# A change to a kernel

A Trainium2 kernel in Tile. Each change is traced through the code before it is run; then its result is given, and at the end why.

## The inputs

From the reference program:

~~~python
D_MODEL = 2048
BATCH = 1
SEQ = 256
DEPTH = 2
CHUNK = 64
Q_BLOCK = 128
N_MIXERS = 2
N_A = (DEPTH + 1) // 2
N_B = DEPTH // 2
SB_HEADS = 16
SB_HEAD_DIM = D_MODEL // SB_HEADS
SB_IN = 3 * SB_HEADS * SB_HEAD_DIM
DSA_HEADS = 16
DSA_KV_HEADS = 4
DSA_GROUP = DSA_HEADS // DSA_KV_HEADS
DSA_HEAD_DIM = D_MODEL // DSA_HEADS
IDX_HEADS = 16
IDX_HEAD_DIM = 64
IDX_TOPK_MAX = 256
DSA_SIZES = (DSA_HEADS * DSA_HEAD_DIM,
             DSA_KV_HEADS * DSA_HEAD_DIM,
             DSA_KV_HEADS * DSA_HEAD_DIM,
             IDX_HEADS * IDX_HEAD_DIM,
             IDX_HEAD_DIM,
             IDX_HEADS)
DSA_IN = sum(DSA_SIZES)
REL_BUCKETS = 32
REL_MAX_DIST = 128
D_FF = 4 * D_MODEL
RMS_EPS = 1e-6
kernel_name = "hybrid_stickbreak_dsa_streaming_trunk"
_drawn_inputs = setup_inputs
def setup_inputs(seed: int = 0) -> dict:
    key = jax.random.key(seed)
    ks = jax.random.split(key, 13)
    f32 = jnp.float32
    d_in = D_MODEL ** -0.5
    return {
        "x": jax.random.normal(ks[0], (BATCH, SEQ, D_MODEL), f32),
        "norm_mix": 1.0 + 0.02 * jax.random.normal(ks[1], (DEPTH, D_MODEL), f32),
        "w_in_a": jax.random.normal(ks[2], (N_A, D_MODEL, SB_IN), f32) * d_in,
        "w_out_a": jax.random.normal(ks[3], (N_A, SB_HEADS * SB_HEAD_DIM, D_MODEL), f32) * (SB_HEADS * SB_HEAD_DIM) ** -0.5,
        "w_in_b": jax.random.normal(ks[4], (N_B, D_MODEL, DSA_IN), f32) * d_in,
        "w_out_b": jax.random.normal(ks[5], (N_B, DSA_HEADS * DSA_HEAD_DIM, D_MODEL), f32) * (DSA_HEADS * DSA_HEAD_DIM) ** -0.5,
        "q_norm_b": 1.0 + 0.02 * jax.random.normal(ks[6], (N_B, DSA_HEAD_DIM), f32),
        "k_norm_b": 1.0 + 0.02 * jax.random.normal(ks[7], (N_B, DSA_HEAD_DIM), f32),
        "rel_bias": 0.5 * jax.random.normal(ks[8], (DSA_HEADS, REL_BUCKETS), f32),
        "norm_mlp": 1.0 + 0.02 * jax.random.normal(ks[9], (DEPTH, D_MODEL), f32),
        "w_up": jax.random.normal(ks[10], (DEPTH, D_MODEL, D_FF), f32) * d_in,
        "w_down": jax.random.normal(ks[11], (DEPTH, D_FF, D_MODEL), f32) * D_FF ** -0.5,
    }
def setup_inputs(seed=0):
    import zlib
    import numpy as np
    out = dict(_drawn_inputs(seed))
    spreads = {}
    factors = {'q_norm_b': 8.0, 'k_norm_b': 8.0}
    for name, (base, spread) in spreads.items():
        noise = np.random.default_rng([zlib.crc32(name.encode()), seed]).standard_normal(out[name].shape)
        drawn = base * np.exp(spread * noise) if base else spread * noise
        out[name] = __import__('jax').numpy.asarray(drawn.astype(out[name].dtype))
    for name, factor in factors.items():
        out[name] = (out[name] * factor).astype(out[name].dtype)
    return out
~~~

## The kernel

This version passes the check below. Parts that the changes do not touch are left out, as marked.

~~~python
from contextlib import ExitStack
import concourse.bass as bass
import concourse.tile as tile
from concourse import mybir
from concourse.masks import make_identity
from concourse._compat import with_exitstack
F32 = mybir.dt.float32
F32R = mybir.dt.float32r
BF16 = mybir.dt.bfloat16
AF = mybir.ActivationFunctionType
OP = mybir.AluOpType
AX = mybir.AxisListType
PSUM = bass.MemoryType.PSUM
P = 128
D = 2048
S = 256
KT = D // P
HEADS = 16
KV = 4
GRP = HEADS // KV
IDX_D = 64
FF = 4 * D
CHUNK = 64
TOPK = 64
EPS = 1e-6
SCALE = P ** -0.5
NEG = -1e38
TAKEN = -3e38
OFF = -1e30
BUCKET_FROM = list(range(8)) + [8, 12, 16, 23, 32, 46, 64, 91]
REL = 383
STEPS = ((3, 5, 9, 11), (3, 5, 9, 11))
WT = 1024
KB = WT // 512
KA = WT // 256
QB = KT // KB
QA = KT // KA
RAW = 5
LEAD = 2
PINNED = 16
HK = KT // 2
LASTF = 5
SPANS = {24: (11, 6), 32: (15, 8)}
RAWS = {"wraw": RAW, "sraw": 2}
BANK = 128
SHIFT = 8
class Raw:
    def __init__(self, src, a, b, tag="wraw"):
        self.src, self.a, self.b, self.tag, self.last, self.ap = src, a, b, tag, None, None
class Item:
    def __init__(self, raws, a, b, mm, moving=False, source=None):
        self.raws, self.a, self.b, self.mm, self.moving, self.post = raws, a, b, mm, moving, []
        self.source = source or (lambda: raws[0].ap)
def plain(src, a, b, mm, moving=False):
    return Item([Raw(src, a, b)], a, b, mm, moving)
@with_exitstack
def trunk(ctx, tc, x, norm_mix, w_in_a, w_out_a, w_in_b, w_out_b, q_norm_b, k_norm_b, rel_bias,
          norm_mlp, w_up, w_down, out):
    nc = tc.nc
    x, out = x[0], out[0]
    w_in_a, w_out_a, w_in_b, w_out_b = w_in_a[0], w_out_a[0], w_in_b[0], w_out_b[0]
    consts = ctx.enter_context(tc.tile_pool(name="consts", bufs=1))
    wpool = ctx.enter_context(tc.tile_pool(name="wpool", bufs=3))
    tmp = ctx.enter_context(tc.tile_pool(name="tmp", bufs=2))
    accp = ctx.enter_context(tc.tile_pool(name="accp", bufs=3, space=PSUM))
    auxp = ctx.enter_context(tc.tile_pool(name="auxp", bufs=2, space=PSUM))
    drp = ctx.enter_context(tc.tile_pool(name="drp", bufs=1, space=bass.MemoryType.DRAM))
    opening = tc.tile_pool(name="opening", bufs=1, reuse_waits="tile")
    early = opening.__enter__()
    act, dve, pool, pe = nc.scalar, nc.vector, nc.gpsimd, nc.tensor
    pinned = [True]
    def pin(ins):
        if pinned[0]:
            tc.keep_in_program_order(ins)
    def copy(o, i, scale=1.0):
        pin(act.activation(o, i, AF.Copy, scale=scale))
    consts.tile([P, 96], F32, name="pad")
    tmp.tile([P, 24], F32, name="pad", bufs=1)
    graw = early.tile([98, P], F32, name="graw")
    nc.scalar.dma_start(graw[0:32, :], norm_mix.rearrange("l (k p) -> (l k) p", p=P))
    act.preload_act_table_set("natural_log_exp_and_others")
    ident = consts.tile([P, P], F32, name="ident")
    make_identity(nc, ident)
    onesf = early.tile([P, P], F32, name="onesf")
    pool.memset(onesf, 1.0)
    tri = early.tile([P, P], F32R, name="tri")
    trif = early.tile([P, P], F32, name="trif")
    pool.affine_select(out=trif, in_=onesf, pattern=[[-1, P]], compare_op=OP.is_ge, fill=0.0,
                       base=0, channel_multiplier=1)
    dve.tensor_copy(tri, trif)
    ones = early.tile([P, P], F32R, name="ones")
    dve.tensor_copy(ones, onesf)
    xs = consts.tile([P, 2, D], F32, name="xs")
    xT = consts.tile([P, KT, 2, S], F32R, name="xT")
    ss = consts.tile([P, 2, 4], F32, name="ss")
    rs = consts.tile([P, 2], F32, name="rs")
    gains = consts.tile([P, 98], F32, name="gains")
    wide = {}
    def load_x(lo, hi):
        pin(nc.sync.dma_start(xs[:, :, lo:hi], x[:, lo:hi].rearrange("(t p) d -> p t d", p=P)))
    def turn_gains(lo, hi):
        ps = auxp.tile([P, 512], F32, name="aux")
        pin(pe.transpose(ps[:, lo:hi], graw[lo:hi, :], ident[lo:hi, lo:hi]))
        pin(dve.tensor_copy(gains[:, lo:hi], ps[:, lo:hi]))
    def more_gains():
        pin(nc.sync.dma_start(graw[64:96, :], norm_mlp.rearrange("l (k p) -> (l k) p", p=P)))
        pin(nc.sync.dma_start(graw[96:97, :], q_norm_b))
        pin(nc.sync.dma_start(graw[97:98, :], k_norm_b))
    def prep(c, col, squares=True, halves=(0, 1)):
        block = [xs[:, t, c * 512:(c + 1) * 512] for t in range(2)]
        if col >= 64:
            for t in range(2):
                even = tmp.tile([P, 2, S], F32, name="jc").rearrange("p a b -> p (a b)")
                copy(even, block[t], scale=rs[:, t:t + 1])
                block[t] = even
        for h in halves:
            ps = auxp.tile([P, 2, S], F32, name="aux")
            for j in range(2):
                kt = 4 * c + 2 * h + j
                ks = slice((2 * h + j) * P, (2 * h + j + 1) * P)
                for t in range(2):
                    pin(pe.transpose(ps[:, j, t * P:(t + 1) * P], block[t][:, ks], ident))
            for j in range(2):
                kt = 4 * c + 2 * h + j
                g = gains[:, col + kt:col + kt + 1]
                copy(xT[:, kt, 0, :], ps[:, j, :], scale=g)
                pin(dve.scalar_tensor_tensor(xT[:, kt, 1, :], ps[:, j, :], g,
                                             xT[:, kt, 0, :].bitcast(F32), op0=OP.mult,
                                             op1=OP.subtract))
        if squares:
            for t in range(2):
                square(c, t)
    def square(c, t):
        junk = tmp.tile([P, 512], BF16, name="junk", bufs=1)
        pin(act.activation(junk, xs[:, t, c * 512:(c + 1) * 512], AF.Square,
                           accum_out=ss[:, t, c:c + 1]))
    def rsqrt(o, m, n):
        y = tmp.tile([P, 8], F32, name="rs_y")
        z = tmp.tile([P, 8], F32, name="rs_z")
        act.activation(y[:, :n], m, AF.Ln)
        act.activation(y[:, :n], y[:, :n], AF.Exp, scale=-0.5)
        dve.tensor_mul(z[:, :n], y[:, :n], y[:, :n])
        dve.tensor_mul(z[:, :n], z[:, :n], m)
        dve.tensor_scalar(z[:, :n], z[:, :n], -0.5, 1.5, op0=OP.mult, op1=OP.add)
        dve.tensor_mul(o, y[:, :n], z[:, :n])
    def row_scale():
        m = tmp.tile([P, 2], F32, name="rs_m")
        dve.tensor_reduce(m, ss, axis=AX.X, op=OP.add)
        dve.tensor_scalar(m, m, 1.0 / D, EPS, op0=OP.mult, op1=OP.add)
        rsqrt(rs, m, 2)
    def row_scale_wide():
        ps = auxp.tile([P, 512], F32, name="aux")
        for t in range(2):
            pe.transpose(ps[:, t * P:(t + 1) * P], rs[:, t:t + 1].to_broadcast([P, P]), ident)
        dve.tensor_copy(wide["RS"], ps[:, :S])
    accs = {}
    def rows(w, r0, nr, c0, ncol):
        return w[r0:r0 + nr, c0:c0 + ncol].rearrange("(a p) c -> p a c", p=P)
    def tokens_out(items, key, w, r0, c0, lhs, q, done, n=KT, apart=False):
        def mm(wh, wl):
            if q == 0 and apart:
                accs[key] = [auxp.tile([P, 512], F32, name="aux") for _ in range(2)]
            elif q == 0:
                acc = accp.tile([P, 2, 512], F32, name="acc")
                accs[key] = [acc[:, t, :] for t in range(2)]
            acc = accs[key]
            for t in range(2):
                for j in range(KB):
                    k = KB * q + j
                    ts = slice(t * P, (t + 1) * P)
                    pin(pe.matmul(acc[t], lhs(k, 0, ts), wh[:, j, :], start=(k == 0), stop=False))
                    pin(pe.matmul(acc[t], lhs(k, 0, ts), wl[:, j, :], start=False, stop=False))
                    pin(pe.matmul(acc[t], lhs(k, 1, ts), wh[:, j, :], start=False,
                                  stop=(k == n - 1)))
        it = plain(rows(w, r0 + KB * P * q, KB * P, c0, 512), KB, 512, mm, True)
        if q == n // KB - 1:
            it.post.append(lambda: done(accs.pop(key)))
        items.append(it)
    def of(x):
        return lambda k, part, ts: x()[:, k, part, ts]
    def feats_out(items, key, w, c0, q, done):
        def mm(wh, wl):
            if q == 0:
                accs[key] = accp.tile([P, 2, 512], F32, name="acc")
            acc = accs[key]
            for j in range(KA):
                k = KA * q + j
                for m in range(2):
                    ms = slice(m * P, (m + 1) * P)
                    pe.matmul(acc[:, m, :], wh[:, j, ms], xT[:, k, :, :], start=(k == 0), stop=False)
                    pe.matmul(acc[:, m, 0:S], wl[:, j, ms], xT[:, k, 0, :], start=False,
                              stop=(k == KT - 1))
        it = plain(rows(w, KA * P * q, KA * P, c0, 256), KA, 256, mm)
        if q == QA - 1:
            it.post.append(lambda: done(accs.pop(key)))
        items.append(it)
    def joined(acc):
        c = tmp.tile([P, 2, S], F32, name="jc")
        u = tmp.tile([P, 2, S], F32, name="ju")
        copy(c, acc[:, :, S:])
        dve.tensor_add(u, acc[:, :, :S], c)
        return u
    def add_residual(c, next_col, acc, scale=None):
        for t in range(2):
            xc = xs[:, t, c * 512:(c + 1) * 512]
            if scale is None:
                dve.tensor_add(xc, acc[t], xc)
            else:
                dve.scalar_tensor_tensor(xc, acc[t], scale[:, t:t + 1], xc,
                                         op0=OP.mult, op1=OP.add)
        if next_col is not None:
            prep(c, next_col)
    def side_by_side(n, parts, m=2, late=0):
        return ([(g, q) for q in range(parts - late) for g in range(m)]
                + [(g, q) for g in range(m) for q in range(parts - late, parts)]
                + [(g, q) for g in range(m, n) for q in range(parts)])
    def out_proj(items, w, L, next_col, m):
        for g, q in side_by_side(4, QB, m, 2):
            tokens_out(items, ("wo", g), w, 0, 512 * g, of(L), q,
                       lambda acc, g=g: add_residual(g, next_col, acc))
    def mlp(l, next_col):
        sec = {}
        def begin(pl):
            sec["pool"] = pl
            sec["xS"] = pl.tile([P, 4, HK, 2, P], F32R, name="xS", bufs=1)
        def stats():
            back = tmp.tile([P, 2], F32, name="back")
            dve.reciprocal(back, rs)
            row_scale()
            sec["rs2"] = tmp.tile([P, 2], F32, name="rs2")
            dve.tensor_mul(sec["rs2"], rs, back)
            dve.tensor_mul(sec["rs2"], sec["rs2"], sec["rs2"])
        def temp(name="t2", bufs=4):
            return sec["pool"].tile([P, WT], F32, name=name, bufs=bufs)
        def whole(b, half):
            t = sec["a", half] = temp().rearrange("p (k t) -> p k t", k=4)
            ks = slice(HK * half + 4 * b, HK * half + 4 * b + 4)
            dve.tensor_add(t, xT[:, ks, 0, :].bitcast(F32), xT[:, ks, 1, :].bitcast(F32))
        def mixed(b, n):
            a11, a21 = sec["a", 0][:, :, :P], sec["a", 0][:, :, P:]
            a12, a22 = sec["a", 1][:, :, :P], sec["a", 1][:, :, P:]
            if n % 2 == 0:
                sec["d", n // 2] = temp().rearrange("p (n k t) -> p n k t", n=2, k=4)
            d = lambda m: sec["d", m // 2][:, m % 2]
            if n == 0:
                dve.tensor_sub(d(0), a21, a22)
            elif n == 1:
                dve.tensor_sub(d(1), d(0), a11)
            elif n == 2:
                dve.tensor_sub(d(2), a11, a21)
            else:
                dve.tensor_add(d(3), a12, d(1))
        def parted(b, m):
            d, x = sec["d", m], sec["xS"][:, 2 * m:2 * m + 2, 4 * b:4 * b + 4]
            for n in range(2):
                copy(x[:, n, :, 0, :], d[:, n])
            for n in range(2):
                dve.tensor_sub(x[:, n, :, 1, :], d[:, n], x[:, n, :, 0, :].bitcast(F32))
        def forms():
            out = []
            for b in range(2):
                out += [lambda b=b: whole(b, 0), lambda b=b: whole(b, 1)]
                out += [lambda b=b, n=n: mixed(b, n) for n in range(4)]
                out += [lambda b=b: parted(b, 0), lambda b=b: parted(b, 1)]
            return out
        def up_done(h, s, acc):
            u = joined(acc)
            dve.scalar_tensor_tensor(u, u, 0.0, u, op0=OP.max, op1=OP.mult)
            hi = h()[:, 2 * s:2 * s + 2, 0, :]
            copy(hi, u)
            dve.tensor_sub(h()[:, 2 * s:2 * s + 2, 1, :], u, hi.bitcast(F32))
        def h_tile(f, kind):
            if (f, kind) not in sec:
                n = {"hS": HK, "hR": 4}[kind]
                sec[f, kind] = sec["pool"].tile([P, n, 2, S], F32R, name=kind, bufs=2 if kind == "hS" else 1)
            return sec[f, kind]
        def up(f, kind, c0, n, m=0):
            its = []
            for s, q in side_by_side(n, QA, m) if m else [(s, q) for s in range(n) for q in range(QA)]:
                feats_out(its, ("up", f, s), w_up[l], c0 + 256 * s, q,
                          lambda acc, s=s: up_done(lambda: h_tile(f, kind), s, acc))
            return its
        def seven(f, c0):
            g, w = {}, w_up[l]
            quarter = lambda k, t: lambda kt, part: xT[:, HK * k + kt, part, t * P:(t + 1) * P]
            summed = lambda n: lambda kt, part: sec["xS"][:, n, kt, part, :]
            def block(k, n, s, tag):
                return Raw(rows(w, 1024 * k + 256 * s, 256, c0 + 512 * n, 512), KB, 512, tag)
            def item(raws, bank, x, s, source, opens=True):
                def mm(wh, wl):
                    acc = bank()
                    on = dict(skip_group_check=not opens)
                    for j in range(KB):
                        k = KB * s + j
                        pe.matmul(acc, x(k, 0), wh[:, j, :], start=opens and k == 0, stop=False, **on)
                        pe.matmul(acc, x(k, 0), wl[:, j, :], start=False, stop=False, **on)
                        pe.matmul(acc, x(k, 1), wh[:, j, :], start=False, stop=k == HK - 1, **on)
                return Item(raws, KB, 512, mm, True, source)
            def pair(n):
                def bank():
                    if "pair" not in g:
                        g["pair"] = accp.tile([P, 2, 512], F32, name="acc")
                    return g["pair"][:, n, :]
                return bank
            def single(name):
                def bank():
                    if name not in g:
                        g[name] = auxp.tile([P, 512], F32, name="aux")
                    return g[name]
                return bank
            first, second = [], []
            for s in range(HK // KB):
                b11, b12 = block(0, 0, s, "wraw"), block(0, 1, s, "sraw")
                b21, b22 = block(1, 0, s, "sraw"), block(1, 1, s, "sraw")
                def sums(s=s, b11=b11, b12=b12, b22=b22):
                    t = g["t", s] = temp().rearrange("p (a b) -> p a b", a=KB)
                    dve.tensor_add(b11.ap, b11.ap, b12.ap)
                    dve.tensor_add(b12.ap, b12.ap, b22.ap)
                    dve.tensor_add(t, b11.ap, b22.ap)
                    return b12.ap
                def last_sum(s=s, b21=b21):
                    dve.tensor_add(b21.ap, g["t", s], b21.ap)
                    return b21.ap
                first += [item([b11], pair(0), quarter(0, 0), s, lambda b=b11: b.ap),
                          item([b22, b12], single("v"), summed(3), s, lambda b=b22: b.ap),
                          item([], pair(1), summed(2), s, sums),
                          item([], single("z"), summed(0), s, lambda b=b11: b.ap)]
                first[-2].uses = [b11, b12, b22]
                first[-1].uses = [b11]
                second += [item([b21], single("y"), quarter(1, 0), s, lambda b=b21: b.ap),
                           item([], pair(0), summed(1), s, lambda s=s: g["t", s], False),
                           item([], pair(1), quarter(1, 1), s, last_sum, False)]
                second[-1].uses = [b21]
            def se(n):
                if "se" not in g:
                    g["se"] = sec["pool"].tile([P, 3, 512], F32, name="se", bufs=1)
                return g["se"][:, n, :]
            def flat(name):
                return tmp.tile([P, 2, S], F32, name=name).rearrange("p a b -> p (a b)")
            def between():
                copy(se(0), pair(0)())
                g["s5"] = flat("jc")
                copy(g["s5"], g["z"])
            def between2():
                dve.tensor_sub(se(1), g["s5"], pair(1)())
                dve.tensor_add(se(2), g["s5"], g["v"])
            def after():
                g["s2"] = flat("jc")
                copy(g["s2"], pair(0)())
                dve.tensor_sub(se(2), se(2), pair(0)())
                dve.tensor_sub(se(1), se(1), pair(0)())
            def after2():
                dve.tensor_add(g["s2"], pair(1)(), g["s2"])
                dve.tensor_add(se(0), g["y"], se(0))
            def square_up(c):
                dve.scalar_tensor_tensor(c, c, 0.0, c, op0=OP.max, op1=OP.mult)
            def turn(c0, c1, kt):
                h = h_tile(f, "hS")
                ps = auxp.tile([P, 2, S], F32, name="aux")
                for j in range(2):
                    for t, c in enumerate((c0, c1)):
                        cs = slice((kt + j) % 4 * P, ((kt + j) % 4 + 1) * P)
                        pe.transpose(ps[:, j, t * P:(t + 1) * P], c[:, cs], ident)
                hi = h[:, kt:kt + 2, 0, :]
                copy(hi, ps)
                dve.tensor_sub(h[:, kt:kt + 2, 1, :], ps, hi.bitcast(F32))
            ends = [after,
                    lambda: (square_up(se(2)), square_up(se(1))),
                    after2,
                    lambda: turn(se(2), se(1), 4),
                    lambda: (square_up(g["s2"]), square_up(se(0))),
                    lambda: turn(se(2), se(1), 6),
                    lambda: turn(se(0), g["s2"], 0),
                    lambda: turn(se(0), g["s2"], 2)]
            return first, second, [between, between2], ends
        def down(f, r0, kinds):
            its, parts = [], [(k, i) for k in kinds for i in range({"hS": HK, "hR": 4}[k])]
            n = len(parts)
            for g in range(4):
                for q in range(n // KB):
                    tokens_out(its, ("dn", g), w_down[l], r0, 512 * g,
                               lambda k, part, ts: sec[f, parts[k][0]][:, parts[k][1], part, ts], q,
                               lambda acc, g=g: down_done(f, g, acc), n,
                               apart=next_col is None and (f, g) == (LASTF, 3))
            return its
        def down_done(f, g, acc):
            if f < LASTF or next_col is not None:
                add_residual(g, next_col if f == LASTF else None, acc, sec["rs2"])
                return
            for t in range(2):
                for i in range(2):
                    half = slice(256 * i, 256 * i + 256)
                    cs = slice(512 * g + 256 * i, 512 * g + 256 * i + 256)
                    dve.scalar_tensor_tensor(xs[:, t, cs], acc[t][:, half], sec["rs2"][:, t:t + 1],
                                             xs[:, t, cs], op0=OP.mult, op1=OP.add)
                    (nc.sync, nc.scalar)[i].dma_start(out[t * P:(t + 1) * P, cs], xs[:, t, cs])
        def spread(many, few):
            out, n = [], 0
            for i, it in enumerate(many):
                out.append(it)
                while n < len(few) and (n + 1) * len(many) <= (i + 1) * len(few):
                    out.append(few[n])
                    n += 1
            return out + few[n:]
        def put(items, at, fs, step=1):
            for n, f in enumerate(fs):
                items[at + n * step].post.append(f)
        base = [0] + [1024 + 1536 * n for n in range(LASTF)]
        items = up(0, "hS", 0, 4, 2)
        items[2 * QA + 1].post.append(stats)
        todo = forms()
        put(items, 5, [lambda n=n: (todo[2 * n](), todo[2 * n + 1]()) for n in range(8)])
        for f in range(LASTF):
            ds = down(f, base[f], ("hS",) if f == 0 else ("hS", "hR"))
            if f + 1 < LASTF:
                ds += up(f + 1, "hR", base[f + 1] + 1024, 2)
            first, second, mid, ends = seven(f + 1, base[f + 1])
            n1, n2 = SPANS[len(ds)]
            items += spread(first, ds[:n1])
            at = len(items) - 1
            items += ds[n1:n1 + 2] + spread(second, ds[n1 + 2:n1 + 2 + n2])
            put(items, at, mid)
            at = len(items) - 1
            items += ds[n1 + 2 + n2:]
            assert len(items) - at >= 5, len(items) - at
            for n, which in enumerate(((0, 1), (2,), (3, 4), (5,), (6, 7))):
                items[at + n].post += [ends[e] for e in which]
        items += down(LASTF, base[LASTF], ("hS",))
        return items, begin
    def mixer_a():
        items = []
        st = {}
        def begin(pl):
            st["pool"] = pl
            st["vs"] = pl.tile([P, 2, D], F32, name="vs", bufs=1)
            st["oT"] = pl.tile([P, HEADS, 2, S], F32R, name="oT", bufs=1)
            st["RSq"] = pl.tile([P, S], F32, name="RSq", bufs=1)
            wide["RS"] = pl.tile([P, S], F32, name="RS", bufs=1)
        def mk(shape, name, dt=F32, bufs=2):
            return st["pool"].tile(shape, dt, name=name, bufs=bufs)
        def v_done(g, acc):
            for t in range(2):
                copy(st["vs"][:, t, g * 512:(g + 1) * 512], acc[t], scale=rs[:, t:t + 1])
        def qk_done(which, hp, acc):
            u = joined(acc)
            r = mk([P, 2, S], which + "T")
            by = st["RSq"] if which == "q" else wide["RS"]
            dve.tensor_mul(r, u, by.unsqueeze(1).to_broadcast([P, 2, S]))
            st[which, hp] = r
        def z_step(hp):
            q, k = st.pop(("q", hp)), st.pop(("k", hp))
            acc = accp.tile([P, 2, 512], F32, name="acc")
# ... lines 453 to 456 left out
            copy(z, acc.rearrange("p a b -> p (a b)")[:, :768])
            e = mk([P, 768], "e", bufs=1)
            dve.scalar_tensor_tensor(e, z, -1.0, z, op0=OP.mult, op1=OP.min)
            act.activation(e, e, AF.Exp)
            act.activation(e, e, AF.Ln, bias=1.0)
            dve.scalar_tensor_tensor(e, z, 0.0, e, op0=OP.max, op1=OP.add)
            causal(e)
            sph = mk([P, 768], "sph", F32R)
# ... lines 465 to 468 left out
        def causal(e):
            for v in (e[:, 0:512].rearrange("p (h t) -> p h t", h=2)[:, :, 0:P],
                      e[:, 512:768].rearrange("p (h t) -> p h t", h=2)):
                pool.affine_select(out=v, in_=v, pattern=[[0, 2], [1, P]], compare_op=OP.is_gt,
                                   fill=0.0, base=0, channel_multiplier=-1)
        def tail_step(hp):
            z, sph, spl = st.pop(("sp", hp))
            acc = accp.tile([P, 2, 512], F32, name="acc")
            late = acc[:, 0, :].rearrange("p (h t) -> p h t", h=2)[:, :, P:S]
            pe.matmul(acc[:, 0, :], tri, sph[:, 0:512], start=True, stop=False)
            for sp in (sph, spl):
                pe.matmul(late, ones, sp[:, 512:768].rearrange("p (h t) -> p h t", h=2),
                          start=False, stop=False)
            pe.matmul(acc[:, 0, :], tri, spl[:, 0:512], start=False, stop=True)
# ... lines 483 to 485 left out
            dve.tensor_sub(a, z, acc.rearrange("p a b -> p (a b)")[:, :768])
            act.activation(a, a, AF.Exp)
            causal(a)
            st["a", hp] = a
        def o_step(hp):
            a, vs, oT = st.pop(("a", hp)), st["vs"], st["oT"]
            ps = auxp.tile([P, 2, S], F32, name="aux")
            for h in range(2):
                hs = slice((2 * hp + h) * P, (2 * hp + h + 1) * P)
                pe.matmul(ps[:, h, :], vs[:, 0, hs], a[:, h * S:(h + 1) * S], start=True, stop=False)
                pe.matmul(ps[:, h, P:S], vs[:, 1, hs], a[:, 512 + h * P:512 + (h + 1) * P],
                          start=False, stop=True)
            oh = oT[:, 2 * hp:2 * hp + 2, 0, :]
            copy(oh, ps)
            dve.tensor_sub(oT[:, 2 * hp:2 * hp + 2, 1, :], ps, oh.bitcast(F32))
        def stats():
            row_scale()
            row_scale_wide()
            dve.tensor_scalar_mul(st["RSq"], wide["RS"], SCALE)
        for g, q in side_by_side(4, QB):
            tokens_out(items, ("v", g), w_in_a, 0, 2 * D + 512 * g, of(lambda: xT), q,
                       lambda acc, g=g: v_done(g, acc))
        for c in range(1, 4):
            items[8 // KB * c - 3].post.append(lambda c=c: prep(c, 0, False))
        for c in range(2, 4):
            items[8 // KB * c - 7].post.append(lambda c=c: load_x(512 * c, 512 * c + 512))
        for n, at in enumerate((3, 4, 6, 7, 8, 10, 11, 12)):
            items[at].post.append(lambda n=n: square(n // 2, n % 2))
        items[2 * QB - 2].post.insert(0, stats)
        b = len(items)
        for hp in range(8):
            for which, c0 in (("q", 0), ("k", D)):
                for q in range(QA):
                    feats_out(items, (which, hp), w_in_a, c0 + 256 * hp, q,
                              lambda acc, which=which, hp=hp: qk_done(which, hp, acc))
        out_proj(items, w_out_a, lambda: st["oT"], 64, 2)
        for hp in range(8):
            n = b + 2 * QA * (hp + 1)
            for d, f in ((0, z_step), (4, tail_step), (7, o_step)):
                items[n + d].post.append(lambda f=f, hp=hp: f(hp))
        return items, begin
    bv_d = drp.tile([HEADS, P, REL], F32, name="bv_d")
    bias = {}
    def bias_rows(pl):
        rb = tmp.tile([P, 32], F32, name="rb", bufs=1)
        tc.keep_in_program_order(nc.scalar.dma_start(
            rb, rel_bias.unsqueeze(1).to_broadcast([HEADS, P // HEADS, 32])))
        bv = pl.tile([P, REL + 1], F32, name="bv", bufs=1)[:, :REL]
        for k, (lo, hi) in enumerate(zip(BUCKET_FROM, BUCKET_FROM[1:] + [256])):
            pool.tensor_copy(bv[:, 256 - hi:256 - lo], rb[:, k:k + 1].to_broadcast([P, hi - lo]))
            lo, hi = max(lo, 1), min(hi, 128)
            if lo < hi:
                pool.tensor_copy(bv[:, 255 + lo:255 + hi],
                                 rb[:, 16 + k:17 + k].to_broadcast([P, hi - lo]))
        bias["rows"] = bv
    def bias_spread(n):
        to = bv_d.rearrange("h (r q) d -> (h r) q d", r=P // HEADS)[:, 4 * n:4 * n + 4, :]
        tc.keep_in_program_order(
            nc.scalar.dma_start(to, bias["rows"].unsqueeze(1).to_broadcast([P, 4, REL])))
    def mixer_b():
        items = []
        st = {}
        def mk(shape, name, dt=F32, bufs=1):
            return st["pool"].tile(shape, dt, name=name, bufs=bufs)
        def begin(pl):
            st["pool"] = pl
            st["oT"] = mk([P, HEADS, 2, S], "oT", F32R)
            st["qiT"] = mk([P, 8, S], "w8")
            st["kiT"] = mk([P, S], "kiT")
            wide["RS"] = mk([P, S], "RS")
            st["wi"] = tmp.tile([P, 2, HEADS], F32, name="wi", bufs=1)
            st["sc"] = mk([P, 384], "sc")
            st["mask"] = mk([P, 384], "mask")
            st["kT"] = mk([P, KV, S], "kT")
            st["vh"] = mk([P, 2, 512], "vh", F32R)
            st["vl"] = mk([P, 2, 512], "vl", F32R)
        TOKS = (slice(0, P), slice(P, 384))
        def stats():
            row_scale()
            row_scale_wide()
        def qi_done(m, acc):
            c = tmp.tile([P, 2, S], F32, name="jc")
            copy(c, acc[:, :, S:])
            dve.tensor_add(st["qiT"][:, 2 * m:2 * m + 2, :], acc[:, :, :S], c)
        def ki_part(q):
            def mm(wh, wl):
                if q == 0:
                    accs["ki"] = accp.tile([P, 2, 512], F32, name="acc")
                acc = accs["ki"]
                for j in range(8):
                    k = 8 * q + j
                    pe.matmul(acc[:80, 0, :], wh[:, j, :], xT[:, k, :, :], start=(k == 0), stop=False)
                    pe.matmul(acc[:80, 0, 0:S], wl[:, j, :], xT[:, k, 0, :], start=False,
                              stop=(k == KT - 1))
            return plain(rows(w_in_b, 8 * P * q, 8 * P, 4096, 80), 8, 80, mm)
        def ki_done():
            acc = accs.pop("ki")
            c = tmp.tile([P, 2, S], F32, name="jc")[:, 0, :]
            u = tmp.tile([P, 2, S], F32, name="ju")[:, 0, :]
            copy(c[:80, :], acc[:80, 0, S:])
            dve.tensor_add(u[:80, :], acc[:80, 0, :S], c[:80, :])
            kiT = st["kiT"]
            dve.tensor_mul(kiT[0:64, :], u[0:64, :], wide["RS"][0:64, :])
            nc.scalar.dma_start(kiT[64:128, :], kiT[0:64, :])
            st["u"] = u
        def wi_step():
            u = st.pop("u")
            ps = auxp.tile([P, 512], F32, name="aux")
            for t in range(2):
                pe.transpose(ps[:, t * P:t * P + 80], u[:80, t * P:(t + 1) * P], ident[:80, :80])
            r32 = tmp.tile([P, 2], F32, name="r32")
            dve.tensor_scalar_mul(r32, rs, HEADS ** -0.5 * IDX_D ** -0.5)
            for t in range(2):
                dve.tensor_scalar(st["wi"][:, t, :], ps[:, t * P + 64:t * P + 80], rs[:, t:t + 1],
                                  r32[:, t:t + 1], op0=OP.mult, op1=OP.mult)
        def score_step(m):
            kiT, sc = st["kiT"], st["sc"]
            halves = [slice(0, 64), slice(64, P)]
            ps = accp.tile([P, 2, 512], F32, name="acc")
            for ts, cs, w in ((slice(0, P), TOKS[0], P), (slice(P, S), TOKS[1], S)):
# ... lines 606 to 620 left out
        def admit():
            dve.memset(st["sc"][0:64, 64:P], NEG)
            dve.memset(st["sc"][0:64, P + 192:384], NEG)
        def top_step():
            for cs in TOKS:
                m8 = tmp.tile([P, 8], F32, name="m8")
                s = st["sc"][:, cs]
                dve.max(out=m8, in_=s)
                dve.match_replace(out=s, in_to_replace=m8, in_values=s, imm_value=TAKEN)
        def mask_step():
            dve.tensor_scalar(st["mask"], st["sc"], -2e38, OFF, op0=OP.is_gt, op1=OP.mult)
        def bias_load(n):
            b = st["bias", n] = mk([P, GRP, 384], "bias", bufs=2)
            for cs, w, base in ((TOKS[0], P, 255), (TOKS[1], S, 127)):
                src = bass.AP(tensor=bv_d.tensor, offset=bv_d.offset + GRP * n * P * REL + base,
                              ap=[[REL - 1, P], [P * REL, GRP], [1, w]])
                nc.scalar.dma_start(b[:, :, cs], src)
        def bias_mask(n, h):
            b = st["bias", n][:, h:h + 2]
            tc.keep_in_program_order(
                dve.tensor_tensor(b, b, st["mask"].unsqueeze(1).to_broadcast([P, 2, 384]), op=OP.add))
        def normed(acc, key):
# ... lines 643 to 646 left out
            sq = tmp.tile([P, 8], F32, name="nsq")
            for t in range(2):
                for h in range(GRP):
                    junk = tmp.tile([P, 512], BF16, name="junk", bufs=1)
# ... lines 651 to 653 left out
            y = tmp.tile([P, 8], F32, name="nry")
# ... lines 655 to 658 left out
        def turned(key, dst, gain):
            r = st.pop(key)
            for t in range(2):
                ps = auxp.tile([P, GRP, P], F32, name="aux")
                for h in range(GRP):
                    pe.transpose(ps[:, h, :], r[:, t, h, :], ident)
                copy(dst[:, :, t * P:(t + 1) * P], ps, scale=gain)
        def v_done(acc):
            for t in range(2):
                copy(st["vh"][:, t, :], acc[t], scale=rs[:, t:t + 1])
                dve.scalar_tensor_tensor(st["vl"][:, t, :], acc[t], rs[:, t:t + 1],
                                         st["vh"][:, t, :].bitcast(F32), op0=OP.mult, op1=OP.subtract)
        def q_turn(n):
            st["qT"] = mk([P, GRP, S], "qTb")
            turned(("qn", n), st["qT"], gains[:, 96:97])
        def logits_step(n):
            qT, kT, b = st.pop("qT"), st["kT"], st.pop(("bias", n))
            l = st["p", n] = mk([P, GRP, 384], "w8")
            mx = tmp.tile([P, 2, GRP], F32, name="mx")
            sm = tmp.tile([P, 2, GRP], F32, name="sm")
            for t, lo, hi in ((0, 0, GRP), (1, 0, GRP // 2), (1, GRP // 2, GRP)):
                cs, w, hs = TOKS[t], P * (t + 1), slice(lo, hi)
                ps = auxp.tile([P, hi - lo, w], F32, name="aux")
# ... lines 682 to 692 left out
        def turn_step(n):
            l = st.pop(("p", n))
            ph, pl = st["pT", n] = mk([P, 3, 512], "ph", F32R), mk([P, 3, 512], "pl", F32R)
            for c in range(3):
                ps = auxp.tile([P, GRP, P], F32, name="aux")
                for h in range(GRP):
                    pe.transpose(ps[:, h, :], l[:, h, c * P:(c + 1) * P], ident)
                ps = ps.rearrange("p h t -> p (h t)")
                copy(ph[:, c, :], ps)
                dve.tensor_sub(pl[:, c, :], ps, ph[:, c, :].bitcast(F32))
        def o_step(n):
# ... lines 704 to 706 left out
            for t, parts in ((0, ((0, 0),)), (1, ((0, 1), (1, 2)))):
                ps = auxp.tile([P, GRP, P], F32, name="aux")
# ... lines 709 to 732 left out
        out_proj(items, w_out_b, lambda: st["oT"], 80, 3)
        def at(i, f, *a):
            items[i].post.append(lambda: f(*a))
        at(k0 + 1, wi_step)
# ... lines 737 to 752 left out
    items = [it for sec in sections for it in sec[0]]
    first = {}
    n = 0
    for its, begin in sections:
        first[n] = begin
        n += len(its)
    parts = {}
# ... lines 760 to 767 left out
    def load(raw):
        home = wpool if raw.tag == "wraw" else now[0]
        raw.ap = home.tile([P, WT], F32, name=raw.tag, bufs=RAWS[raw.tag])[:, :raw.a * raw.b].rearrange(
            "p (a b) -> p a b", a=raw.a)
        pin(nc.sync.dma_start(raw.ap, raw.src))
    def loads(done, most=None):
        n, full = 0, set()
        for raw in list(queue):
# ... lines 776 to 785 left out
    def split(i):
        if i < len(items):
            it = items[i]
            pair = wpool.tile([P, 2 * WT + BANK], F32R, name="w")
            at = SHIFT if it.moving else 0
            wh, wl = (pair[:, at + h * WT:at + h * WT + it.a * it.b].rearrange(
                "p (a b) -> p a b", a=it.a) for h in range(2))
            raw = it.source()
            copy(wh, raw)
            pin(dve.tensor_sub(wl, raw, wh.bitcast(F32)))
            parts[i] = wh, wl
# ... lines 797 to 814 left out
    for i, it in enumerate(items):
        if i in first:
# ... lines 817 to 821 left out
            section = tc.tile_pool(name=f"section{i}", bufs=1, reuse_waits="tile")
# ... lines 823 to 831 left out
_INS = ["x", "norm_mix", "w_in_a", "w_out_a", "w_in_b", "w_out_b", "q_norm_b", "k_norm_b", "rel_bias",
        "norm_mlp", "w_up", "w_down"]
_OUTS = [((1, 256, 2048), "float32")]
def kernel(**inputs):
# ... lines 836 to 840 left out
    for name in _INS:
        a = np.ascontiguousarray(inputs[name])
        arrays[f"in_{name}_dram"] = a
        args.append(nc.dram_tensor(f"in_{name}_dram", a.shape, mybir.dt.from_np(a.dtype),
                                   kind="ExternalInput").ap())
    for i, (shape, dtype) in enumerate(_OUTS):
        args.append(nc.dram_tensor(f"out_{i}_dram", shape, mybir.dt.from_np(np.dtype(dtype)),
# ... lines 848 to 853 left out
~~~

## The check

Each version is built for the chip and then run in the instruction-level simulator with its race detector on. The run must end, and the outputs must be finite and agree with the reference within bounds. A version can fail by a data race, a semaphore race, a deadlock, NaN or inf, wrong values, a read of memory that it has not written, or a refusal by the build. The simulator fills memory that was never written with NaN and refuses most reads of bytes that still belong to an earlier tile. Tile gives a tile its slot at its first write; tiles of one tag take their slots in the order in which the code first writes them, while other ready work may be reordered; a deadlock over slots is found when the kernel is built.

## Change 1, to the kernel above

~~~diff
--- before.py
+++ after.py
@@ -39,9 +39,10 @@
 LEAD = 2
 PINNED = 16
 HK = KT // 2
-LASTF = 5
-SPANS = {24: (11, 6), 32: (15, 8)}
-RAWS = {"wraw": RAW, "sraw": 2}
+LASTF = 7
+SPAN = (9, 2, 5)
+EARLY = 5
+RAWS = {"wraw": RAW, "sraw": 4}
 BANK = 128
 SHIFT = 8
 class Raw:
@@ -232,15 +233,19 @@
             dve.tensor_mul(sec["rs2"], sec["rs2"], sec["rs2"])
         def temp(name="t2", bufs=4):
             return sec["pool"].tile([P, WT], F32, name=name, bufs=bufs)
+        def draft(n):
+            if "draft" not in sec:
+                sec["draft"] = sec["pool"].tile([P, 4, WT], F32, name="hS", bufs=2)
+            return sec["draft"][:, n, :]
         def whole(b, half):
-            t = sec["a", half] = temp().rearrange("p (k t) -> p k t", k=4)
+            t = sec["a", half] = draft(half).rearrange("p (k t) -> p k t", k=4)
             ks = slice(HK * half + 4 * b, HK * half + 4 * b + 4)
             dve.tensor_add(t, xT[:, ks, 0, :].bitcast(F32), xT[:, ks, 1, :].bitcast(F32))
         def mixed(b, n):
             a11, a21 = sec["a", 0][:, :, :P], sec["a", 0][:, :, P:]
             a12, a22 = sec["a", 1][:, :, :P], sec["a", 1][:, :, P:]
             if n % 2 == 0:
-                sec["d", n // 2] = temp().rearrange("p (n k t) -> p n k t", n=2, k=4)
+                sec["d", n // 2] = draft(2 + n // 2).rearrange("p (n k t) -> p n k t", n=2, k=4)
             d = lambda m: sec["d", m // 2][:, m % 2]
             if n == 0:
                 dve.tensor_sub(d(0), a21, a22)
@@ -263,22 +268,24 @@
                 out += [lambda b=b, n=n: mixed(b, n) for n in range(4)]
                 out += [lambda b=b: parted(b, 0), lambda b=b: parted(b, 1)]
             return out
+        def square_up(c):
+            act.activation(c, c, AF.Relu)
+            act.activation(c, c, AF.Square)
         def up_done(h, s, acc):
             u = joined(acc)
-            dve.scalar_tensor_tensor(u, u, 0.0, u, op0=OP.max, op1=OP.mult)
+            square_up(u)
             hi = h()[:, 2 * s:2 * s + 2, 0, :]
             copy(hi, u)
             dve.tensor_sub(h()[:, 2 * s:2 * s + 2, 1, :], u, hi.bitcast(F32))
-        def h_tile(f, kind):
-            if (f, kind) not in sec:
-                n = {"hS": HK, "hR": 4}[kind]
-                sec[f, kind] = sec["pool"].tile([P, n, 2, S], F32R, name=kind, bufs=2 if kind == "hS" else 1)
-            return sec[f, kind]
-        def up(f, kind, c0, n, m=0):
+        def h_tile(f):
+            if f not in sec:
+                sec[f] = sec["pool"].tile([P, HK, 2, S], F32R, name="hS", bufs=2)
+            return sec[f]
+        def up():
             its = []
-            for s, q in side_by_side(n, QA, m) if m else [(s, q) for s in range(n) for q in range(QA)]:
-                feats_out(its, ("up", f, s), w_up[l], c0 + 256 * s, q,
-                          lambda acc, s=s: up_done(lambda: h_tile(f, kind), s, acc))
+            for s, q in side_by_side(4, QA):
+                feats_out(its, ("up", s), w_up[l], 256 * s, q,
+                          lambda acc, s=s: up_done(lambda: h_tile(0), s, acc))
             return its
         def seven(f, c0):
             g, w = {}, w_up[l]
@@ -315,18 +322,18 @@
                 def sums(s=s, b11=b11, b12=b12, b22=b22):
                     t = g["t", s] = temp().rearrange("p (a b) -> p a b", a=KB)
                     dve.tensor_add(b11.ap, b11.ap, b12.ap)
-                    dve.tensor_add(b12.ap, b12.ap, b22.ap)
+                    pool.dma_start(b12.ap, b22.src, accum_op=OP.add)
                     dve.tensor_add(t, b11.ap, b22.ap)
-                    return b12.ap
+                    return b22.ap
                 def last_sum(s=s, b21=b21):
                     dve.tensor_add(b21.ap, g["t", s], b21.ap)
                     return b21.ap
                 first += [item([b11], pair(0), quarter(0, 0), s, lambda b=b11: b.ap),
-                          item([b22, b12], single("v"), summed(3), s, lambda b=b22: b.ap),
-                          item([], pair(1), summed(2), s, sums),
-                          item([], single("z"), summed(0), s, lambda b=b11: b.ap)]
-                first[-2].uses = [b11, b12, b22]
-                first[-1].uses = [b11]
+                          item([b12, b22], single("v"), summed(3), s, sums),
+                          item([], single("z"), summed(0), s, lambda b=b11: b.ap),
+                          item([], pair(1), summed(2), s, lambda b=b12: b.ap)]
+                first[-2].uses = [b11]
+                first[-1].uses = [b12]
                 second += [item([b21], single("y"), quarter(1, 0), s, lambda b=b21: b.ap),
                            item([], pair(0), summed(1), s, lambda s=s: g["t", s], False),
                            item([], pair(1), quarter(1, 1), s, last_sum, False)]
@@ -347,40 +354,34 @@
             def after():
                 g["s2"] = flat("jc")
                 copy(g["s2"], pair(0)())
+                dve.tensor_add(se(0), g["y"], se(0))
                 dve.tensor_sub(se(2), se(2), pair(0)())
+            def after2():
                 dve.tensor_sub(se(1), se(1), pair(0)())
-            def after2():
                 dve.tensor_add(g["s2"], pair(1)(), g["s2"])
-                dve.tensor_add(se(0), g["y"], se(0))
-            def square_up(c):
-                dve.scalar_tensor_tensor(c, c, 0.0, c, op0=OP.max, op1=OP.mult)
-            def turn(c0, c1, kt):
-                h = h_tile(f, "hS")
-                ps = auxp.tile([P, 2, S], F32, name="aux")
-                for j in range(2):
+            def turn(n, c0, c1):
+                h, kts = h_tile(f), slice(4 * n, 4 * n + 4)
+                acc = accp.tile([P, 2, 512], F32, name="acc")
+                ps = acc.rearrange("p a (k t) -> p (a k) t", k=2)
+                for k in range(4):
                     for t, c in enumerate((c0, c1)):
-                        cs = slice((kt + j) % 4 * P, ((kt + j) % 4 + 1) * P)
-                        pe.transpose(ps[:, j, t * P:(t + 1) * P], c[:, cs], ident)
-                hi = h[:, kt:kt + 2, 0, :]
+                        pe.transpose(ps[:, k, t * P:(t + 1) * P], c[:, k * P:(k + 1) * P], ident)
+                hi = h[:, kts, 0, :]
                 copy(hi, ps)
-                dve.tensor_sub(h[:, kt:kt + 2, 1, :], ps, hi.bitcast(F32))
-            ends = [after,
+                dve.tensor_sub(h[:, kts, 1, :], ps, hi.bitcast(F32))
+            ends = [after, after2,
                     lambda: (square_up(se(2)), square_up(se(1))),
-                    after2,
-                    lambda: turn(se(2), se(1), 4),
-                    lambda: (square_up(g["s2"]), square_up(se(0))),
-                    lambda: turn(se(2), se(1), 6),
-                    lambda: turn(se(0), g["s2"], 0),
-                    lambda: turn(se(0), g["s2"], 2)]
+                    lambda: (square_up(se(0)), square_up(g["s2"])),
+                    None, lambda: turn(1, se(2), se(1)), None, lambda: turn(0, se(0), g["s2"])]
             return first, second, [between, between2], ends
-        def down(f, r0, kinds):
-            its, parts = [], [(k, i) for k in kinds for i in range({"hS": HK, "hR": 4}[k])]
-            n = len(parts)
+        def down(f):
+            its, n = [], HK // KB
             for g in range(4):
-                for q in range(n // KB):
-                    tokens_out(its, ("dn", g), w_down[l], r0, 512 * g,
-                               lambda k, part, ts: sec[f, parts[k][0]][:, parts[k][1], part, ts], q,
-                               lambda acc, g=g: down_done(f, g, acc), n,
+                for q in range(n):
+                    at = (q + n // 2) % n
+                    tokens_out(its, ("dn", g), w_down[l], 1024 * f + KB * P * (at - q), 512 * g,
+                               lambda k, part, ts, d=KB * (at - q): sec[f][:, k + d, part, ts], q,
+                               lambda acc, g=g: down_done(f, g, acc), HK,
                                apart=next_col is None and (f, g) == (LASTF, 3))
             return its
         def down_done(f, g, acc):
@@ -405,27 +406,31 @@
         def put(items, at, fs, step=1):
             for n, f in enumerate(fs):
                 items[at + n * step].post.append(f)
-        base = [0] + [1024 + 1536 * n for n in range(LASTF)]
-        items = up(0, "hS", 0, 4, 2)
-        items[2 * QA + 1].post.append(stats)
+        ds = up()
+        ds[2 * QA + 1].post.append(stats)
         todo = forms()
-        put(items, 5, [lambda n=n: (todo[2 * n](), todo[2 * n + 1]()) for n in range(8)])
-        for f in range(LASTF):
-            ds = down(f, base[f], ("hS",) if f == 0 else ("hS", "hR"))
-            if f + 1 < LASTF:
-                ds += up(f + 1, "hR", base[f + 1] + 1024, 2)
-            first, second, mid, ends = seven(f + 1, base[f + 1])
-            n1, n2 = SPANS[len(ds)]
+        put(ds, 5, [lambda n=n: (todo[2 * n](), todo[2 * n + 1]()) for n in range(8)])
+        for f in range(LASTF + 1):
+            ds += down(f)
+        items, late = ds[:16 - EARLY], []
+        ds = ds[16 - EARLY:]
+        n1, n2, n3 = SPAN
+        for f in range(1, LASTF + 1):
+            first, second, mid, ends = seven(f, 1024 * f)
             items += spread(first, ds[:n1])
+            for n, e in late:
+                items[n].post.append(e)
             at = len(items) - 1
-            items += ds[n1:n1 + 2] + spread(second, ds[n1 + 2:n1 + 2 + n2])
+            items += ds[n1:n1 + n2] + spread(second, ds[n1 + n2:n1 + n2 + n3])
             put(items, at, mid)
             at = len(items) - 1
-            items += ds[n1 + 2 + n2:]
-            assert len(items) - at >= 5, len(items) - at
-            for n, which in enumerate(((0, 1), (2,), (3, 4), (5,), (6, 7))):
-                items[at + n].post += [ends[e] for e in which]
-        items += down(LASTF, base[LASTF], ("hS",))
+            late = [(at + n, e) for n, e in enumerate(ends) if e]
+            if f == LASTF:
+                late = [(at + max(n - 1, 0), e) for n, e in enumerate(e for e in ends if e)]
+            ds = ds[n1 + n2 + n3:]
+        items += ds
+        for n, e in late:
+            items[n].post.append(e)
         return items, begin
     def mixer_a():
         items = []
~~~

### Trace

1. The hunks, in order.
- Constants: `LASTF = 7`, `SPAN = (9, 2, 5)`, `EARLY = 5`; `sraw` goes from 2 to 4 slots.
- `draft(n)`: one `[P, 4, WT]` F32 tile under tag `hS`, in place of four `t2` tiles in `whole` and `mixed`.
- `square_up` moves to ACT (Relu, then Square). `h_tile(f)` has only `hS`; `hR` goes. `up()` covers columns 0 to 1023.
- `sums`: b12 gets b22 by `pool.dma_start(..., accum_op=OP.add)`; item order becomes pair(0), v, z, pair(1), with new `uses`.
- `after`/`after2` are regrouped; `turn` takes an `accp` tile for four k-tiles.
- `down(f)` rotates its k order. The last hunk is the new interleave with `late`.

2. Coverage. `up` makes 4*256 = 1024 columns, and `seven(f, 1024 * f)` for f = 1..7 makes 1024 each, 8192 = FF in all. In `down`, HK // KB = 4 parts. q=0: at=2, r0 = 1024f + 512, rows start there, k+d = 4,5. q=2: at=0, r0 = 1024f - 512, `r0 + KB*P*q` = 1024f, k+d = 0,1. q=3: at=1, rows 1024f+256, k+d = 2,3. Rows and h tiles agree, start falls at k=0 and stop at k=7.

3. List lengths. `ds` = 16 + 8*16 = 144; 11 go first, 7*16 = 112 are spread, 21 remain. Iteration f takes five leftovers (for f=1 up 11..15, otherwise down(f-2) 11..15), then down(f-1) 0..10. A spread of 16 and 9 gives F0 F1 d0 F2 F3 d1 F4 F5 d2 F6 F7 d3 F8 d4 F9 F10 d5 ..., 25 items, so `late` up to at+7 exists.

4. Is `xS` written before it is read? Forms sit on ds[5..12]; b=0's `parted` is on ds[8], before F1 reads kt 0,1. b=1's `parted` is on ds[12] = d1, position 5. kt 4 is first read by an s=2 item, F9 at position 14. Both halves are written earlier.

5. Do draft and `hS` tiles deadlock? Draft is first written at ds[5], h(0) at item 6 by `up_done` s=0: two slots. Draft is last read at ds[12]. h(1) is first written by turn(1) in iteration 2, position 4, with no earlier demand. For a middle f, h(f) is written at position 4, while h(f-1) is read until d4, position 13; h(f+1) comes an iteration later. At most two live. Draft is 4*1024*4 = 16384 bytes, h is 8*2*256*4 = 16384, so the tag does not grow. Reuse of draft for b=1 overwrites quarters already read by `mixed` and `parted` of b=0, tracked accesses of one tile.

6. Is h(f) complete before down(f-1+1) reads it? turn(0) is at at+7 = position 6; down(f) starts at d5, position 16. For f=0, `up_done` s=3 is at ds[15] = d4 and down(0) starts at d5. For f=7 the steps land at at+0, +0, +1, +2, +3, +4; five down(6) items follow `at`, down(7) starts at at+6. Closed.

7. PSUM. `accp` holds 3 pairs of banks, `auxp` 2 banks, 8 in total. At the boundary pair(f), dn2 and the new pair live: three. pair(f) ends with `after2` at position 0, dn2 at position 2. turn(1) comes at position 4, dn3 at 5, turn(0) at 6: new pair, dn3 and one turn, as turn(1) needs only its copy and subtract to leave. No older tile waits for a younger one. In `auxp`, y is last read in `after` at `at`, v opens at F1, z at F2; z and v leave in `between` and `between2` before y opens. The old turn's aux request is gone, which is what lets turns overlap v and z.

8. `turn` view: `p a (k t) -> p (a k) t` gives [P,4,256]; k 0,1 in bank 0 and k 2,3 in bank 1, each transpose 128 columns inside one bank. ACT and DVE read PSUM, legal; DVE has one PSUM input. Columns `k * P` match the old `(kt + j) % 4`.

9. `sums` algebra. b11 becomes W11+W12 while b12 is still raw; then b12 becomes W12+W22; t = W11+W12+W22. v returns raw b22, z takes b11, pair(1) takes b12: the same products as before, only reordered. b11's raw split for F0 precedes the overwrite in the code.

10. The accumulating DMA. It is issued from GpSimd, F32 to F32, SBUF destination; the Trainium skill's DMA page allows accumulate on that queue only, and warns that any other access of the same bytes must be waited for. Other accesses: the sync load of b12 (earlier write), the DVE add reading b12 (earlier read), the pair(1) split (later read). All go through the same tile AP, so each gets a completion wait. The source is `b22.src` in DRAM, a read-only input of the same [P,2,512] shape; destination elements are each named once. Its 256 runs of 2 KiB are few. Lines 836 to 840 build `nc` and are left out, so whether anything there limits this queue cannot be seen.

11. Slots of `sraw` and `t2`. b12 lives to pair(1), b22 to v; `uses` name b11 for z and b12 for pair(1), and b22 is in v's `raws`. t also reads b22 and b11 at v's split, inside those lives. Two s groups fit in 4 slots. Four t's per f fill `t2`'s 4; they end in `last_sum`, before the next f's `sums`. The guard in `loads` is left out.

12. Space: `sraw` +2*4096 = +8192 bytes, `hR` -4*2*256*4 = -8192. Net zero in the section pool.

13. The ends. `after`: s2 copy, se0 += y, se2 -= pair(0). `after2`: se1 -= pair(0), s2 += pair(1). Squares follow at +2 and +3, turns later, so each combination is final before squaring. s2 in `jc` lives to at+7, one of two slots; no `joined` or `prep` runs in that window. `se` has one slot, next written at the following `between`. Relu then Square in place equals max(c,0)*c. `stats` at ds[9] sets rs2 before the first `down_done` at ds[19].

14. Last layer, group 3: `apart` takes two aux tiles with v, z, y gone. With `next_col`, `prep` overwrites xT during down(7), after every `seven` product.

15. Weighing: no fault follows from the printed lines. The riskiest new access is the accumulate into `b12.ap`; it closes because the load, the DVE read and the later split all name the same tile. What remains is the unseen `loads` guard, the unseen construction of `nc` and slightly larger rounding from two more seven-product blocks. The forecast is a pass.

Verdict before the run: it passes the check (chance of passing: 80 in 100).

### Result

The version passed the check. It also gave the right result on a Trainium2 chip.

## Why change 1 passed

A near version deadlocked:

~~~text
DeadlockException: Deadlock detected!
Tile t2_3607 (needed by I-3608, InstTensorTensor from kernel.py::251) is waiting for a slot of tag 't2' (without tag= or offset=, a tile's tag is its name) of pool 'section128' (bufs=4); all of that tag's slots are held by t2_3526, t2_3528, t2_3531, t2_3553.
Tile wraw_3796 (needed by I-3797, InstDMACopy from kernel.py::770) is waiting for a slot of tag 'wraw' (without tag= or offset=, a tile's tag is its name) of pool 'wpool' (bufs=5); all of that tag's slots are held by wraw_3428, wraw_3581, wraw_3690, wraw_3711, wraw_3767.
[cut]
~~~

From that version to this one:

~~~diff
--- before.py
+++ after.py
@@ -234,6 +234,10 @@
         def temp(name="t2", bufs=4):
             return sec["pool"].tile([P, WT], F32, name=name, bufs=bufs)
+        def draft(n):
+            if "draft" not in sec:
+                sec["draft"] = sec["pool"].tile([P, 4, WT], F32, name="hS", bufs=2)
+            return sec["draft"][:, n, :]
         def whole(b, half):
-            t = sec["a", half] = temp().rearrange("p (k t) -> p k t", k=4)
+            t = sec["a", half] = draft(half).rearrange("p (k t) -> p k t", k=4)
             ks = slice(HK * half + 4 * b, HK * half + 4 * b + 4)
             dve.tensor_add(t, xT[:, ks, 0, :].bitcast(F32), xT[:, ks, 1, :].bitcast(F32))
@@ -242,5 +246,5 @@
             a12, a22 = sec["a", 1][:, :, :P], sec["a", 1][:, :, P:]
             if n % 2 == 0:
-                sec["d", n // 2] = temp().rearrange("p (n k t) -> p n k t", n=2, k=4)
+                sec["d", n // 2] = draft(2 + n // 2).rearrange("p (n k t) -> p n k t", n=2, k=4)
             d = lambda m: sec["d", m // 2][:, m % 2]
             if n == 0:
@@ -372,9 +376,10 @@
             return first, second, [between, between2], ends
         def down(f):
-            its = []
+            its, n = [], HK // KB
             for g in range(4):
-                for q in range(HK // KB):
-                    tokens_out(its, ("dn", g), w_down[l], 1024 * f, 512 * g,
-                               lambda k, part, ts: sec[f][:, k, part, ts], q,
+                for q in range(n):
+                    at = (q + n // 2) % n
+                    tokens_out(its, ("dn", g), w_down[l], 1024 * f + KB * P * (at - q), 512 * g,
+                               lambda k, part, ts, d=KB * (at - q): sec[f][:, k + d, part, ts], q,
                                lambda acc, g=g: down_done(f, g, acc), HK,
                                apart=next_col is None and (f, g) == (LASTF, 3))
@@ -421,4 +426,6 @@
             at = len(items) - 1
             late = [(at + n, e) for n, e in enumerate(ends) if e]
+            if f == LASTF:
+                late = [(at + max(n - 1, 0), e) for n, e in enumerate(e for e in ends if e)]
             ds = ds[n1 + n2 + n3:]
         items += ds
~~~

The easiest place to break is tag `t2`, with `bufs=4`. In `sums`, `g["t", s]` holds a slot until `last_sum`, in `second`. The b=1 forms stand on ds[9] to ds[12], and ds[11] is d0, which follows F0 and F1 of `seven(1)`.

In the near version `whole(1, 0)`, `whole(1, 1)` and `mixed(1, 0)` took three of the four `t2` slots, and the sum of F1 took the other. `mixed(1, 2)` on d0 then asked for a fifth tile. Its own instruction, `dve.tensor_sub(d(2), a11, a21)`, reads the tile of `sec["a", 0]`, so that slot cannot leave first. The sum did not leave either: its readers, in `second`, stand behind d0 in the code and likely wait for slots themselves.

The message fits: t2_3607, wanted by a TensorTensor, waits on t2_3526, t2_3528, t2_3531 and t2_3553. The match of these ids to the forms and the sum is likely; the message does not name them. The `wraw` wait is likely a consequence.

`draft(half)` and `draft(2 + n // 2)` keep all four form pieces in one tile of tag `hS`, so only the sums use `t2`, four per f. That tile takes one of two `hS` slots, h(0) the other, and h(1) is first written an iteration later. The deciding rule, that slots are granted in the code's first-write order, comes from the stated rules of the check.

The trace in hindsight. The forecast was right. Steps 5 and 11 decided it together: one draft beside h(0) in two `hS` slots, and four sums in four `t2` slots. Neither says what draft prevents, the b=1 forms meeting the first sum in `t2`, and step 15 names the accumulating DMA as the riskiest access instead. Step 10's claim that each access of `b12.ap` gets a completion wait rested on the builder's tracking; the pass and the chip's right result support it for this kernel. Steps 10 and 11 also left open the unseen construction of `nc` and the unseen guard in `loads`; the result settles both for this version, and the rounding doubt of step 15 as well.

To carry over. When work is interleaved anew, count for each tag the tiles still held at each first write, in code order. Here temporaries shared a tag with sums that are released only in a later phase, and an instruction that needs a new slot while reading a holder of the old ones cannot proceed when all of the tag's slots are held and no other holder can leave first.
